# Router logits computed directly with tokens on the output partitions, replacing the transposed partial products and their recombination

A Trainium2 kernel in raw Bass, reviewed for correctness before it was run.

## The reference

~~~python
import jax, jax.numpy as jnp
from jax import lax
import numpy as np
D_MODEL = 1024
BATCH = 1
SEQ = 256
DEPTH = 1
CONV_WIDTH = 512
CONV_KERNEL = 3
N_HEADS = 8
HEAD_DIM = 64
ATTN_WIDTH = N_HEADS * HEAD_DIM
MOBA_BLOCK = 256
MOBA_TOPK = 3
QUERY_CHUNK = 32
N_GROUPS = 4
EXPERTS_PER_GROUP = 8
N_EXPERTS = N_GROUPS * EXPERTS_PER_GROUP
EXPERT_TOPK = 2
D_EXPERT = 256
LN_EPS = 1e-5
IN_COLS = 3 * CONV_WIDTH + 3 * ATTN_WIDTH + 2 * D_MODEL
SPLITS = [CONV_WIDTH, 2 * CONV_WIDTH, 3 * CONV_WIDTH,
          3 * CONV_WIDTH + ATTN_WIDTH, 3 * CONV_WIDTH + 2 * ATTN_WIDTH,
          3 * CONV_WIDTH + 3 * ATTN_WIDTH, 3 * CONV_WIDTH + 3 * ATTN_WIDTH + D_MODEL]
kernel_name = 'hybrid_conv_moba_hmoe'
def layer_norm(x, g, b):
    xf = x.astype(jnp.float32)
    mu = jnp.mean(xf, axis=-1, keepdims=True)
    var = jnp.mean(jnp.square(xf - mu), axis=-1, keepdims=True)
    return ((xf - mu) * lax.rsqrt(var + LN_EPS) * g + b).astype(x.dtype)
def causal_depthwise_conv(u, w):
    return lax.conv_general_dilated(
        u, w[:, None, :].astype(u.dtype), window_strides=(1,),
        padding=[(CONV_KERNEL - 1, 0)], dimension_numbers=('NWC', 'WIO', 'NWC'),
        feature_group_count=u.shape[-1])
def alibi_slopes():
    return jnp.asarray(2.0 ** (-8.0 * np.arange(1, N_HEADS + 1) / N_HEADS), jnp.float32)
def moba_attention(q, k, v, slopes):
    nb_, h_, s_, hd = q.shape
    s_pad = -(-s_ // MOBA_BLOCK) * MOBA_BLOCK
    pad = ((0, 0), (0, 0), (0, s_pad - s_), (0, 0))
    nblk = s_pad // MOBA_BLOCK
    kb = jnp.pad(k, pad).reshape(nb_, h_, nblk, MOBA_BLOCK, hd)
    vb = jnp.pad(v, pad).reshape(nb_, h_, nblk, MOBA_BLOCK, hd)
    kmean = jnp.mean(kb, axis=3)
    topk = min(MOBA_TOPK, nblk)
    n_chunks = s_ // QUERY_CHUNK
    qc = q.reshape(nb_, h_, n_chunks, QUERY_CHUNK, hd).transpose(2, 0, 1, 3, 4)
    scale = HEAD_DIM ** -0.5
    bidx = jnp.arange(nb_)[:, None, None, None]
    hidx = jnp.arange(h_)[None, :, None, None]
    offs = jnp.arange(MOBA_BLOCK)
    blk_ids = jnp.arange(nblk)
    def chunk_step(args):
        ci, qi = args
        t = ci * QUERY_CHUNK + jnp.arange(QUERY_CHUNK)
        own = (ci * QUERY_CHUNK) // MOBA_BLOCK
        gate = jnp.einsum('bhqd,bhnd->bhqn', qi, kmean).astype(jnp.float32)
        gate = jnp.where(blk_ids < own, gate, -jnp.inf)
        _, sel = lax.top_k(gate, topk)
        sel_valid = sel < own
        k_sel = kb[bidx, hidx, sel]
        v_sel = vb[bidx, hidx, sel]
        pos_past = sel[..., None] * MOBA_BLOCK + offs
        s_past = jnp.einsum('bhqd,bhqnkd->bhqnk', qi, k_sel).astype(jnp.float32) * scale
        s_past = s_past - slopes[:, None, None, None] * (t[:, None, None] - pos_past)
        s_past = jnp.where(sel_valid[..., None], s_past, -jnp.inf)
        k_own = lax.dynamic_slice_in_dim(kb, own, 1, axis=2)[:, :, 0]
        v_own = lax.dynamic_slice_in_dim(vb, own, 1, axis=2)[:, :, 0]
        pos_own = own * MOBA_BLOCK + offs
        s_own = jnp.einsum('bhqd,bhkd->bhqk', qi, k_own).astype(jnp.float32) * scale
        s_own = s_own - slopes[:, None, None] * (t[:, None] - pos_own)
        s_own = jnp.where(pos_own <= t[:, None], s_own, -jnp.inf)
        scores = jnp.concatenate(
            [s_past.reshape(nb_, h_, QUERY_CHUNK, topk * MOBA_BLOCK), s_own], axis=-1)
        p = jax.nn.softmax(scores, axis=-1).astype(v.dtype)
        p_past = p[..., :topk * MOBA_BLOCK].reshape(nb_, h_, QUERY_CHUNK, topk, MOBA_BLOCK)
        p_own = p[..., topk * MOBA_BLOCK:]
        return (jnp.einsum('bhqnk,bhqnkd->bhqd', p_past, v_sel)
                + jnp.einsum('bhqk,bhkd->bhqd', p_own, v_own))
    out = lax.map(chunk_step, (jnp.arange(n_chunks), qc))
    return out.transpose(1, 2, 0, 3, 4).reshape(nb_, h_, s_, hd)
def hybrid_mixer(x, w_in, conv_w, w_out_conv, w_out_attn, w_o, slopes):
    nb_, s_, _ = x.shape
    proj = jnp.einsum('bsd,dc->bsc', x, w_in)
    c_b, c_c, c_x, q, k, v, g_a, g_b = jnp.split(proj, SPLITS, axis=-1)
    y_conv = jnp.einsum('bsc,cd->bsd', c_b * causal_depthwise_conv(c_c * c_x, conv_w), w_out_conv)
    heads = lambda z: z.reshape(nb_, s_, N_HEADS, HEAD_DIM).transpose(0, 2, 1, 3)
    o = moba_attention(heads(q), heads(k), heads(v), slopes)
    o = o.transpose(0, 2, 1, 3).reshape(nb_, s_, ATTN_WIDTH)
    y_attn = jnp.einsum('bsc,cd->bsd', o, w_out_attn)
    y = jax.nn.sigmoid(g_a) * y_conv + jax.nn.sigmoid(g_b) * y_attn
    return jnp.einsum('bsd,de->bse', y, w_o)
def hierarchical_moe(x, w_router_group, w_router_expert, w_gate, w_up, w_down):
    nb_, s_, d_ = x.shape
    xt = x.reshape(-1, d_)
    g_prob = jax.nn.softmax((xt @ w_router_group).astype(jnp.float32), axis=-1)
    g_top_p, g_top = lax.top_k(g_prob, 1)
    e_logits = (xt @ w_router_expert).astype(jnp.float32).reshape(-1, N_GROUPS, EXPERTS_PER_GROUP)
    e_in_group = jnp.take_along_axis(e_logits, g_top[:, :, None], axis=1)[:, 0]
    e_top_logit, e_top = lax.top_k(e_in_group, EXPERT_TOPK)
    gate = g_top_p * jax.nn.softmax(e_top_logit, axis=-1)
    expert_id = g_top * EXPERTS_PER_GROUP + e_top
    combine = jnp.sum(jax.nn.one_hot(expert_id, N_EXPERTS, dtype=jnp.float32)
                      * gate[..., None], axis=1)
    h = (jax.nn.silu(jnp.einsum('td,edf->tef', xt, w_gate))
         * jnp.einsum('td,edf->tef', xt, w_up)
         * combine[..., None].astype(x.dtype))
    return jnp.einsum('tef,efd->td', h, w_down).reshape(nb_, s_, d_)
def setup_inputs(seed: int = 0) -> dict:
    key = jax.random.key(seed)
    ks = jax.random.split(key, 16)
    beta = (8.0 * DEPTH) ** -0.25
    nrm = lambda k, shape, sc: jax.random.normal(k, shape, jnp.float32) * sc
    ones = lambda n: jnp.ones((n,), jnp.float32)
    col_scale = jnp.concatenate([
        ones(CONV_WIDTH), ones(CONV_WIDTH), beta * ones(CONV_WIDTH),
        ones(ATTN_WIDTH), ones(ATTN_WIDTH), beta * ones(ATTN_WIDTH), ones(2 * D_MODEL)])
    return {
        'x': nrm(ks[0], (BATCH, SEQ, D_MODEL), 1.0),
        'w_in': nrm(ks[1], (DEPTH, D_MODEL, IN_COLS), D_MODEL ** -0.5) * col_scale,
        'conv_w': nrm(ks[2], (DEPTH, CONV_KERNEL, CONV_WIDTH), CONV_KERNEL ** -0.5),
        'w_out_conv': nrm(ks[3], (DEPTH, CONV_WIDTH, D_MODEL), beta * CONV_WIDTH ** -0.5),
        'w_out_attn': nrm(ks[4], (DEPTH, ATTN_WIDTH, D_MODEL), beta * ATTN_WIDTH ** -0.5),
        'w_o': nrm(ks[5], (DEPTH, D_MODEL, D_MODEL), beta * D_MODEL ** -0.5),
        'ln1_g': 1.0 + nrm(ks[6], (DEPTH, D_MODEL), 0.02),
        'ln1_b': nrm(ks[7], (DEPTH, D_MODEL), 0.02),
        'w_router_group': nrm(ks[8], (DEPTH, D_MODEL, N_GROUPS), D_MODEL ** -0.5),
        'w_router_expert': nrm(ks[9], (DEPTH, D_MODEL, N_EXPERTS), D_MODEL ** -0.5),
        'w_gate': nrm(ks[10], (DEPTH, N_EXPERTS, D_MODEL, D_EXPERT), beta * D_MODEL ** -0.5),
        'w_up': nrm(ks[11], (DEPTH, N_EXPERTS, D_MODEL, D_EXPERT), beta * D_MODEL ** -0.5),
        'w_down': nrm(ks[12], (DEPTH, N_EXPERTS, D_EXPERT, D_MODEL), beta * D_EXPERT ** -0.5),
        'ln2_g': 1.0 + nrm(ks[13], (DEPTH, D_MODEL), 0.02),
        'ln2_b': nrm(ks[14], (DEPTH, D_MODEL), 0.02),
    }
def reference(x, w_in, conv_w, w_out_conv, w_out_attn, w_o, ln1_g, ln1_b,
              w_router_group, w_router_expert, w_gate, w_up, w_down, ln2_g, ln2_b):
    alpha = (2.0 * DEPTH) ** 0.25
    slopes = alibi_slopes()
    for l in range(DEPTH):
        mix = hybrid_mixer(x, w_in[l], conv_w[l], w_out_conv[l], w_out_attn[l], w_o[l], slopes)
        x = layer_norm(alpha * x + mix, ln1_g[l], ln1_b[l])
        ffn = hierarchical_moe(x, w_router_group[l], w_router_expert[l], w_gate[l], w_up[l], w_down[l])
        x = layer_norm(alpha * x + ffn, ln2_g[l], ln2_b[l])
    return x
_drawn_inputs = setup_inputs
def setup_inputs(seed=0):
    import zlib
    import numpy as np
    out = dict(_drawn_inputs(seed))
    spreads = {}
    factors = {'ln1_b': 2.755, 'ln2_g': 7.51, 'ln2_b': 7.873, 'ln1_g': 2.675}
    for name, (base, spread) in spreads.items():
        noise = np.random.default_rng([zlib.crc32(name.encode()), seed]).standard_normal(out[name].shape)
        drawn = base * np.exp(spread * noise) if base else spread * noise
        out[name] = __import__('jax').numpy.asarray(drawn.astype(out[name].dtype))
    for name, factor in factors.items():
        out[name] = (out[name] * factor).astype(out[name].dtype)
    return out
~~~

## The kernel before

This version passed the check below.

Parts that the change does not touch are left out, as marked.

~~~python
import numpy as np
import concourse.bass as bass
from concourse import mybir
from contextlib import ExitStack
F32 = mybir.dt.float32
F32R = mybir.dt.float32r
BF16 = mybir.dt.bfloat16
I32 = mybir.dt.int32
ALU = mybir.AluOpType
ACT = mybir.ActivationFunctionType
AX = mybir.AxisListType
P = 128
SEQ, DM = 256, 1024
TT = SEQ // P
KC = DM // P
CW, AW = 512, 512
CC = CW // P
NH, HD = 8, 64
NG, EPG, DE = 4, 8, 256
NE = NG * EPG
FC = DE // P
QE = 4
NQ = NE // QE
SLOTS = P // QE
NL = NG + NE
EPS = 1e-5
ALPHA = 2.0 ** 0.25
SCALE = HD ** -0.5
MASKED = -1e30
MAX_ROUNDS = NQ + TT * SEQ // SLOTS
N_CONSTS = 11
N_SMALL = 16 * 7
FAR = 1000000
COL_B, COL_C, COL_X, COL_Q, COL_K, COL_V = (CW * i for i in range(6))
COL_GA = 3 * CW + 3 * AW
COL_GB = COL_GA + DM
GRP = 2 * P
NRAW, NSPL = 2, 4
HALF = 512
X1_PARTS = TT
Y_PIECES = ((4, 0, HALF), (5, HALF, HALF + HALF // 2), (6, HALF + HALF // 2, DM))
NY = len(Y_PIECES)
WARM_X, WARM_UNIT, WARM_NORM = 4, 4, 4
WARM_ROUND = 4, 3
WARM_LAST = 2, 4, 6
WARM_ROUTE = 9
KHALF = KC // 2
KPARTS = ((0, 1), (1, 2), (2, KHALF), (KHALF, 6), (6, KC))
XG_BANK = 4, 7, 5, 4, 7
GATE_PARTS = ((0, 2), (2, KHALF), (KHALF, KC))
NK = len(KPARTS)
def hybrid_block(nc, x, w_in, conv_w, w_out_conv, w_out_attn, w_o, ln1_g, ln1_b,
# ... lines 53 to 68 left out
    with ctx:
        def sb(name, shape, dt=F32, where=ctx):
            return where.enter_context(nc.sbuf_tensor(name, shape, dt))
        def sem(name):
            return ctx.enter_context(nc.semaphore(name))
# ... lines 74 to 100 left out
        gu0 = sb("gu0", [P, QE, 2, KC, DE])
        dn_scope = ExitStack()
        qT = sb("qT", [P, CC, SEQ], where=dn_scope)
        kT = sb("kT", [P, CC, SEQ], where=dn_scope)
# ... lines 105 to 117 left out
        convw = sb("convw", [P, CC, 3], where=dn_scope)
        dn_scope.close()
        dn = sb("dn", [P, QE, FC, DM])
        zx_scope = ExitStack()
        zx = sb("zx", [P, TT, DM], where=zx_scope)
        zx_scope.close()
        x1T_scope = ExitStack()
        sb("x1T_gap", [P, 5 * KC * DE], where=x1T_scope)
        x1T = sb("x1T", [P, KC, SEQ], where=x1T_scope)
        x1T_scope.close()
        mix_scope = ExitStack()
        xh = sb("xh", [P, KC, SEQ], F32R, mix_scope)
        xl = sb("xl", [P, KC, SEQ], F32R, mix_scope)
# ... lines 131 to 133 left out
        wl = sb("wl", [P, NSPL, KC * P], F32R, mix_scope)
        mix_scope.close()
        gu1 = sb("gu1", [P, QE, 2, KC, DE])
        z_scope = ExitStack()
        zh = sb("zh", [P, CC, SEQ], F32R, z_scope)
        zl = sb("zl", [P, CC, SEQ], F32R, z_scope)
        z_scope.close()
        dn_z_scope = ExitStack()
        dn_z = sb("dn_z", [P, FC, DM], where=dn_z_scope)
        dn_z_scope.close()
        lng = sb("lng", [P, DM])
        lnb = sb("lnb", [P, DM])
        o_scope = ExitStack()
        oh = sb("oh", [P, CC, SEQ], F32R, o_scope)
        ol = sb("ol", [P, CC, SEQ], F32R, o_scope)
        o_scope.close()
        dn_o_scope = ExitStack()
        dn_o = sb("dn_o", [P, FC, DM], where=dn_o_scope)
        dn_o_scope.close()
        ln_row = sb("ln_row", [P, 2, DM])
        y_scope = ExitStack()
        yh = sb("yh", [P, 2, SEQ], F32R, y_scope)
        yl = sb("yl", [P, 2, SEQ], F32R, y_scope)
        y_scope.close()
        lT_scope = ExitStack()
        lT = sb("lT", [P, TT, P], where=lT_scope)
        lT_scope.close()
        xg_scope = ExitStack()
        xg = sb("xg", [P, KC, P], where=xg_scope)
        xg_scope.close()
        h_scope = ExitStack()
        hs = sb("hs", [P, DE], where=h_scope)
        sb("h_gap", [P, DM - DE - FC * P], where=h_scope)
        hT = sb("hT", [P, FC, P], where=h_scope)
        h_scope.close()
        ys = sb("ys", [P, DM])
        comb_scope = ExitStack()
        hot = sb("hot", [P, TT, 2, NE], BF16, comb_scope)
        part = sb("part", [P, TT, NE], where=comb_scope)
        share = sb("share", [P, 2, TT, NG + 1], where=comb_scope)
        comb_scope.close()
        sg_scope = ExitStack()
        sg = sb("sg", [P, DE], where=sg_scope)
        sg_scope.close()
        yt1_scope = ExitStack()
        yt1 = sb("yt1", [P, SEQ], where=yt1_scope)
        yt1_scope.close()
        put = sb("put", [P, SEQ])
        raw1_scope = ExitStack()
        raw1 = sb("raw1", [P, KC * GRP], where=raw1_scope)
        raw1_scope.close()
        x1p = sb("x1p", [P, TT, KC, P])
        sig_scope = ExitStack()
        sig = sb("sig", [P, 2, 2 * SEQ], where=sig_scope)
        sig_scope.close()
        offs_scope = ExitStack()
        offs = sb("offs", [P, TT, NL], where=offs_scope)
        sb("offs_gap", [P, DM - TT * NL], where=offs_scope)
        route_scope = ExitStack()
        wr_scope = ExitStack()
        wr = sb("wr", [P, KC, 2 * NL], where=wr_scope)
        rsum_b = sb("rsum_b", [P, 2 * NL], where=wr_scope)
        wr_scope.close()
        rt_scope = ExitStack()
        rt = sb("rt", [P, 4, TT, NL], where=rt_scope)
        top = sb("top", [P, TT, 8], where=rt_scope)
        top_id = sb("top_id", [P, TT, 8], mybir.dt.uint32, rt_scope)
        passed = sb("passed", [P, MAX_ROUNDS + 1, NQ], where=rt_scope)
        chosen = sb("chosen", [P, TT, NE], BF16, rt_scope)
        quad_f = sb("quad_f", [P, MAX_ROUNDS + 1], where=rt_scope)
        rounds_i = sb("rounds_i", [P, 1, 16], I32, rt_scope)
        sb("rt_gap", [P, 55], where=rt_scope)
        before = sb("before", [P, P], BF16, route_scope)
        ones_b = sb("ones_b", [P, P], BF16, route_scope)
        zeros_b = sb("zeros_b", [P, P], BF16, route_scope)
        expert_id = sb("expert_id", [P, NE], mybir.dt.uint32, route_scope)
        group_key = sb("group_key", [P, NG], where=route_scope)
        round_id = sb("round_id", [P, MAX_ROUNDS + 1], where=route_scope)
        neg_mean = sb("neg_mean", [P, TT], where=route_scope)
        rounds_f = sb("rounds_f", [P, 4, 16], where=route_scope)
        both = sb("both", [P, NL], where=route_scope)
        route_scope.close()
        rt_scope.close()
        offs_scope.close()
        dn_r = sb("dn_r", [P, FC, DM])
        bank = [ctx.enter_context(nc.psum_tensor(f"bank{i}", [P, HALF], F32)) for i in range(8)]
        gu = [gu0, gu1]
        raw = [raw0, raw1]
        yt = [yt0, yt1]
        dn_early = [dn_z, dn_o, dn_x, dn_r]
        NE_EARLY = len(dn_early)
        result = gu0[:, 0, 0, :, :].rearrange("p k c -> p (k c)").rearrange("p (t d) -> p t d", t=TT)
        spare = gu0[:, 0, 1, :, :].rearrange("p k c -> p (k c)")
        scaled, less_scaled, centred = (spare[:, i * HALF:(i + 1) * HALF] for i in range(3))
        by_rstd, by_mean = (gu0[:, 1, i, 0, 0:TT * P].rearrange("p (t s) -> p t s", t=TT) for i in range(2))
        e_in, e_out = share[:, 0, :, :], share[:, 1, :, :]
# ... lines 230 to 275 left out
        yh_done = sem("yh_done")
        yl_done = sem("yl_done")
        dve_link = sem("dve_link")
        nmax_done = sem("nmax_done")
        moment_done = sem("moment_done")
        rstd_done = sem("rstd_done")
        z_sb = [sem(f"z_sb{t}") for t in range(TT)]
        neg_mean_done = sem("neg_mean_done")
        x1p_done = sem("x1p_done")
        acc_done = sem("acc_done")
        wrb_done = sem("wrb_done")
        bias_ps = sem("bias_ps")
        bias_read = sem("bias_read")
        x1_done = sem("x1_done")
        x1T_ps = sem("x1T_ps")
        parts_ps = sem("parts_ps")
        lT_done = sem("lT_done")
        logit_ps = sem("logit_ps")
        gexp_in = sem("gexp_in")
        gexp_done = sem("gexp_done")
        routed = sem("routed")
        chosen_done = sem("chosen_done")
        offs_read = sem("offs_read")
        rank_ps = sem("rank_ps")
        rank_read = sem("rank_read")
        rounds_done = sem("rounds_done")
        quads_done = sem("quads_done")
        y_link = sem("y_link")
        rstd2_done = sem("rstd2_done")
        scaled_done = sem("scaled_done")
        centred_done = sem("centred_done")
        diag_done = sem("diag_done")
# ... lines 308 to 325 left out
        added = sem("added")
        phase_a = ([("q", 0), ("q", 1), ("k", 0), ("k", 1), ("v", 0), ("v", 1)]
                   + [(n, c) for c in range(CC // 2) for n in ("cc", "cx", "cb")])
        lead = [("ga", 0), ("gb", 0), ("ca", 0)]
        NA = len(phase_a)
        PB = NA + len(lead)
        JP = KC // 2
        START = {"q": COL_Q, "k": COL_K, "v": COL_V, "cc": COL_C, "cx": COL_X, "cb": COL_B,
                 "ga": COL_GA, "gb": COL_GB}
        sequence = (phase_a + lead
                    + [x for j in range(JP - 1) for x in (("ga", j + 1), ("gb", j + 1), ("ca", j + 1), ("wo", j))]
                    + [("wo", JP - 1)])
        UNITS = 2 * len(sequence)
        U0 = 2 * PB
        UPJ = 8
        APART_AT = P // 2
        AHEAD = NSPL - 2
        UA = 12
        LAST_PROBS = UA + 3 * CC
        assert UPJ % NSPL == 0 and UNITS == U0 + UPJ * (JP - 1) + 2
        def unit(n):
            return sequence[n // 2][0], 2 * sequence[n // 2][1] + n % 2
        def evacuated(n):
            mine = ("q", "k", "v", "cc")
            on_act = unit(n)[0] in mine
            return on_act, sum((unit(m)[0] in mine) == on_act for m in range(n + 1))
        block = ctx.enter_context(nc.Block())
        @block.sync
        def _(sp):
            def load_pair(slot, kind, idx, first=False):
                s = raw_in[slot]
# ... lines 357 to 426 left out
                        load_dn_early(2)
            n = len(sequence) - 1
            sp.wait_ge(lo_done, 2 * (n - NRAW + 1))
            load_pair(n % NRAW, *sequence[n])
            sp.wait_ge(unit_done, UNITS - 6)
            load_gu(1, 1, [0], parts=[1])
            sp.wait_ge(lo_done, UNITS - 2)
            load_gu(1, 1, [1], parts=[0])
            sp.wait_ge(unit_done, UNITS - 4)
            load_dn_early(0)
            load_dn_early(1)
            sp.wait_ge(unit_done, UNITS - 2)
            load_gu(1, 1, [2, 3], parts=[0])
            sp.wait_ge(acc_done, 2 * TT)
            load_gu(1, 1, [3], parts=[1])
            sp.wait_ge(parts_ps, TT)
            load_gu(1, 1, [2], parts=[1])
            sp.wait_ge(offs_read, TT)
            load_dn_early(3, slice(0, 1))
            sp.wait_ge(x1p_done, TT)
            load_gu(1, 1, [0], parts=[0])
            def through(q):
                return sp.value_load(bounds[0:1, bass.ds(q, 1)], min_val=1, max_val=MAX_ROUNDS)
            sp.wait_ge(rounds_done, 1)
            over = through(1)
            for i, (lo, hi) in enumerate(GATE_PARTS):
                ks = slice(lo, hi)
                sp.wait_ge(gate_ps[i], over)
                sp.dma_start(gu0[:, :, 0, ks, :], wg_v[:, 2 * QE:3 * QE, ks, :]).then_inc(gate2_in, 16)
                if i == 0:
                    sp.wait_ge(quads_done, 1)
# ... lines 458 to 489 left out
        def _(pool):
            linked = [0]
            def link(ins):
                linked[0] += 1
                ins.then_inc(pool_link, 1)
                pool.wait_ge(pool_link, linked[0])
            def const(ins):
                ins.then_inc(consts, 1)
            link(pool.memset(ident[:, :], 0.0))
            pool.affine_select(out=ident[:, :], in_=ident[:, :], compare_op=ALU.not_equal, fill=1.0,
                               base=0, pattern=[[-1, P]], channel_multiplier=1).then_inc(ident_done, 1)
            link(pool.iota(dist[:, 0, :], pattern=[[1, P]], base=0, channel_multiplier=-1,
                           allow_small_or_imprecise_dtypes=True))
            link(pool.affine_select(out=dist[:, 0, :], in_=dist[:, 0, :], compare_op=ALU.is_ge,
                                    fill=MASKED, base=0, pattern=[[-1, P]], channel_multiplier=1))
            const(pool.iota(dist[:, 1, :], pattern=[[1, P]], base=-P, channel_multiplier=-1,
                            allow_small_or_imprecise_dtypes=True))
            const(pool.tensor_copy(dist[:, 2, :], dist[:, 0, :]))
            link(pool.memset(before[:, :], 1.0))
# ... lines 509 to 522 left out
            for dst, src in ((convw[:, :, 0], convw_v[:, :, 0]), (convw[:, :, 1], convw_v[:, :, 1]),
                             (convw[:, :, 2], convw_v[:, :, 2]), (gcol[:, :], gcol_v), (bcol[:, :], bcol_v),
                             (wrg[:, :, :], wrg_v), (wre[:, :, :], wre_v)):
                pool.dma_start(dst, src, allow_slow_non_contiguous=True).then_inc(small_in, 16)
            pool.wait_ge(consts, N_CONSTS)
            for t in range(TT):
# ... lines 529 to 539 left out
            for t in range(TT):
                into = x1n[:, t, :].rearrange("q (p k) -> q k p", k=KC)
                link(pool.tensor_tensor(into, x1p[:, t, :, :], by_chunk[0], ALU.mult))
                pool.tensor_tensor(into, into, by_chunk[1], ALU.add).then_inc(x1_done, 1)
            pool.wait_ge(x1_done, X1_PARTS)
            for i, v in enumerate((ln2_g, ln2_b)):
# ... lines 546 to 554 left out
        def _(act):
# ... lines 556 to 600 left out
            for n in range(2):
                for h in range(2):
                    act.wait_ge(first_in[h], 16)
                    ks = slice(h * KC // 2, (h + 1) * KC // 2)
                    ins = act.activation(wh[:, n, :].rearrange("p (k c) -> p k c", k=KC)[:, ks, :],
                                         raw0[:, :].rearrange("p (k c) -> p k c", k=KC)
                                         [:, ks, n * P:(n + 1) * P], ACT.Copy)
                    ins.then_inc(hi_done if h else first_hi, 1)
            for n in range(U0):
                kind, c = unit(n)
# ... lines 611 to 699 left out
            for t in range(TT):
                act.wait_ge(rstd2_done, t + 1)
                act.activation(by_rstd[:, t, :], ident[:, :], ACT.Copy, scale=rstd[:, t:t + 1]).then_inc(diag_done, 1)
                if t == 0:
                    act.wait_ge(diag_done, 1)
# ... lines 705 to 712 left out
        def _(dve):
            linked = [0]
            def link(ins):
                linked[0] += 1
                ins.then_inc(dve_link, 1)
                dve.wait_ge(dve_link, linked[0])
            def low(n, j=None):
# ... lines 720 to 726 left out
            def attention(i):
                c = i // 3
                if i % 3 == 0 and c < CC:
                    for j in range(2):
# ... lines 731 to 733 left out
                        dve.scalar_tensor_tensor(
                            sc[:, j, :, :], dist[:, :, :], float(2.0 ** (-8.0 * (2 * c + j + 1) / NH)),
                            bank[j][:, 0:3 * P].rearrange("p (b k) -> p b k", b=3),
                            ALU.mult, ALU.add).then_inc(score_sb, 1)
                    for j in range(2):
                        dve.wait_ge(score_sb, 2 * c + j + 1)
                        dve.tensor_reduce(nmax[:, j, 0:1], sc[:, j, 0, :], AX.X, ALU.max, negate=True)
                        dve.tensor_reduce(nmax[:, j, 1:2], sc[:, j, 1:3, :], AX.XY, ALU.max,
                                          negate=True).then_inc(nmax_done, 1)
                if i % 3 == 1 and c < CC:
                    dve.wait_ge(exp_done, 2 * c + 2)
# ... lines 745 to 763 left out
            for n in range(2):
                for h in range(2):
                    dve.wait_ge(hi_done if h else first_hi, n + 1)
                    ks = slice(h * KC // 2, (h + 1) * KC // 2)
                    ins = dve.tensor_tensor(wl[:, n, :].rearrange("p (k c) -> p k c", k=KC)[:, ks, :],
                                            raw0[:, :].rearrange("p (k c) -> p k c", k=KC)
                                            [:, ks, n * P:(n + 1) * P],
                                            wh[:, n, :].bitcast(F32).rearrange("p (k c) -> p k c", k=KC)[:, ks, :],
                                            ALU.subtract)
                    ins.then_inc(lo_done if h else first_lo, 1)
            for n in range(2, NSPL):
                low(n)
            def scale_router():
                dve.wait_ge(consts, N_CONSTS)
                dve.wait_ge(small_in, N_SMALL)
                dve.tensor_tensor(both[:, :], ident[:, 0:NL], ident[:, APART_AT:APART_AT + NL], ALU.add)
                for v, cols in ((wrg, slice(0, NG)), (wre, slice(NG, NL))):
                    for w, o in ((gcol, 0), (bcol, NL)):
                        ins = dve.tensor_tensor(wr[:, :, o + cols.start:o + cols.stop], v[:, :, :],
                                                w[:, :].unsqueeze(2).to_broadcast([P, KC, cols.stop - cols.start]),
                                                ALU.mult)
                link(ins)
                dve.tensor_reduce(rsum_b[:, :], wr[:, :, :].rearrange("p k c -> p c k"), AX.X,
                                  ALU.add).then_inc(wrb_done, 1)
            for n in range(U0):
                kind, c = unit(n)
                src = bank[4 + n % 2][:, 0:SEQ]
                u, cv = u_t[:, c % 2, :], cv_t[:, c % 2, :]
                if n == 8:
                    scale_router()
                if UA <= n < U0 - 2 and kind != "cb":
# ... lines 795 to 806 left out
                if kind == "cx":
                    dve.wait_ge(evac_v, evacuated(n)[1])
                    link(dve.tensor_scalar(cv, u[:, 2:], convw[:, c, 2:3], None, ALU.mult))
                    link(dve.scalar_tensor_tensor(cv, u[:, 1:1 + SEQ], convw[:, c, 1:2], cv,
                                                  ALU.mult, ALU.add))
                    link(dve.scalar_tensor_tensor(cv, u[:, 0:SEQ], convw[:, c, 0:1], cv,
                                                  ALU.mult, ALU.add))
                if n + NSPL < U0 + AHEAD:
                    low(n + NSPL)
# ... lines 816 to 820 left out
            def y_chunk(j, m, done):
# ... lines 822 to 826 left out
                dve.tensor_tensor(yt[m][:, :], sig[:, m, 0:SEQ], sig[:, m, SEQ:2 * SEQ],
                                  ALU.add).then_inc(y_done, 1)
            def y_low(j, m):
                dve.wait_ge(yh_done, 2 * j + m + 1)
# ... lines 831 to 834 left out
            def add_x(t, h):
                dve.wait_ge(unit_done, U0 + UPJ)
                dve.scalar_tensor_tensor(bank[2 * t + h][:, :], x1[:, t, h * HALF:(h + 1) * HALF], ALPHA,
                                         bank[2 * t + h][:, :], ALU.mult, ALU.add).then_inc(seeded, 1)
            for j in range(JP - 1):
                for i in range(UPJ):
# ... lines 841 to 849 left out
            def variance(t):
                link(dve.bn_aggr(moments[:, t, :], stats[:, t, :, :]))
                dve.tensor_scalar(moments[:, t, 1:2], moments[:, t, 1:2], EPS, None,
                                  ALU.add).then_inc(moment_done, 1)
            dve.wait_ge(bias_ps, 1)
            dve.tensor_copy(rsum_b[:, :], bank[4][:, 0:2 * NL]).then_inc(bias_read, 1)
            for t in range(TT):
                dve.wait_ge(z_sb[t], 1)
                dve.bn_stats(stats[:, t, 0, :], zx[:, t, 0:HALF])
                dve.wait_ge(z_sb[t], 2)
                link(dve.bn_stats(stats[:, t, 1, :], zx[:, t, HALF:DM]))
                variance(t)
            dve.wait_ge(rstd_done, 2)
            dve.scalar_tensor_tensor(neg_mean[:, :], moments[:, :, 0], -1.0, rstd[:, :],
                                     ALU.mult, ALU.mult).then_inc(neg_mean_done, 1)
            def take_parts(t):
                dve.wait_ge(parts_ps, t + 1)
                dve.tensor_copy(lT[:, t, :], bank[4 + t][:, 0:P]).then_inc(lT_done, 1)
            take_parts(0)
            dve.wait_ge(neg_mean_done, 1)
            dve.wait_ge(bias_read, 1)
            for t in range(TT):
                ins = dve.scalar_tensor_tensor(offs[:, t, :], rsum_b[:, 0:NL], neg_mean[:, t:t + 1],
                                               rsum_b[:, NL:2 * NL], ALU.mult, ALU.add)
            take_parts(1)
            link(ins)
            def over(v, n):
                return v.unsqueeze(2).to_broadcast([P, TT, n])
            def first_max(v, key, n, top, eq, hot, scratch, op=ALU.is_equal):
                link(dve.tensor_reduce(top, v, AX.X, ALU.max))
                for t in range(TT):
                    ins = dve.scalar_tensor_tensor(eq[:, t, :], v[:, t, :], top[:, t:t + 1], key,
                                                   ALU.is_ge, ALU.mult)
                link(ins)
                link(dve.tensor_reduce(scratch, eq, AX.X, ALU.max))
                link(dve.tensor_tensor(hot, eq, over(scratch, n), op))
            logit = rt[:, 0, :, :]
            gl, el = logit[:, :, 0:NG], logit[:, :, NG:NL]
            masked = rt[:, 1, :, 0:NE]
            hot1, hot2, top1, top2 = hot[:, :, 0, :], hot[:, :, 1, :], top[:, :, 0], top[:, :, 1]
            geq, gother = (rt[:, i, 0, 0:TT * NG].rearrange("p (t g) -> p t g", g=NG) for i in (2, 3))
            gtop, tmp, gsum, w1, w2 = (rs[:, i, :] for i in range(5))
            dve.wait_ge(logit_ps, 1)
            for t in range(TT):
                ins = dve.scalar_tensor_tensor(logit[:, t, :], bank[4][:, t * NL:(t + 1) * NL],
                                               rstd[:, t:t + 1], offs[:, t, :], ALU.mult, ALU.add
                                               ).then_inc(offs_read, 1)
            dve.wait_ge(offs_read, TT)
            first_max(gl, group_key[:, :], NG, gtop, geq, gother, tmp, ALU.not_equal)
            link(dve.scalar_tensor_tensor(masked.rearrange("p t (g e) -> p t g e", g=NG),
                                          gother.unsqueeze(3).to_broadcast([P, TT, NG, EPG]), MASKED,
                                          el.rearrange("p t (g e) -> p t g e", g=NG), ALU.mult, ALU.add))
            for t in range(TT):
                ins = dve.max(top[:, t, :], masked[:, t, :])
            link(ins)
            for t in range(TT):
                ins = dve.max_index(top_id[:, t, :], top[:, t, :], masked[:, t, :])
            link(ins)
            dve.tensor_tensor(hot[:, :, :, :], expert_id[:, :].unsqueeze(1).unsqueeze(1).to_broadcast(
                [P, TT, 2, NE]), top_id[:, :, 0:2].unsqueeze(3).to_broadcast([P, TT, 2, NE]),
                ALU.is_equal).then_inc(routed, 1)
            dve.wait_ge(routed, 1)
            dve.tensor_tensor(chosen[:, :, :], hot1, hot2, ALU.add).then_inc(chosen_done, 1)
            dve.tensor_tensor(e_in[:, :, 0:NG], gl, over(gtop, NG), ALU.subtract)
            dve.tensor_tensor(e_in[:, :, NG], top2, top1, ALU.subtract).then_inc(gexp_in, 1)
            dve.wait_ge(chosen_done, 1)
            dve.wait_ge(rank_ps, 1)
            ranks = bank[5][:, 0:TT * NE].rearrange("p (t n) -> p t n", t=TT)
            link(dve.scalar_tensor_tensor(rank[:, :, :], ranks, float(FAR), chosen[:, :, :], ALU.add, ALU.mult))
            counts = bank[5][0:1, TT * NE:(TT + 1) * NE].rearrange("p (q e) -> p q e", q=NQ)
            rf, ri = rounds_f[0:1, :, :], rounds_i[0:1, 0, 0:NQ]
# ... lines 921 to 928 left out
            dve.engine_nop().then_inc(rank_read, 1)
            link(dve.tensor_scalar(ri, rf[:, 0, NQ:2 * NQ], float(SLOTS - 1), None, ALU.add))
            link(dve.tensor_scalar(ri, ri, SLOTS.bit_length() - 1, None, ALU.logical_shift_right))
            link(dve.tensor_scalar(rf[:, 0, NQ:2 * NQ], ri, 1.0, None, ALU.max))
            for i in range(3):
                d = 1 << i
                link(dve.tensor_tensor(rf[:, i + 1, NQ:2 * NQ], rf[:, i, NQ:2 * NQ],
                                       rf[:, i, NQ - d:2 * NQ - d], ALU.add))
            dve.tensor_scalar(bounds[0:1, NQ + 1:NQ + 2], rf[:, 3, 2 * NQ - 1:2 * NQ], -1.0, None, ALU.add)
            dve.tensor_copy(bounds[0:1, 0:NQ + 1], rf[:, 3, NQ - 1:2 * NQ]).then_inc(rounds_done, 1)
            n_c = MAX_ROUNDS + 1
            link(dve.tensor_tensor(passed[0:1, :, :], round_id[0:1, :].unsqueeze(2).to_broadcast([1, n_c, NQ]),
                                   rf[:, 3, NQ:2 * NQ].unsqueeze(1).to_broadcast([1, n_c, NQ]), ALU.is_ge))
            link(dve.tensor_reduce(quad_f[0:1, :], passed[0:1, :, :], AX.X, ALU.add))
            dve.tensor_scalar(quad_of[0:1, :], quad_f[0:1, :], float(NQ - 1), None, ALU.min).then_inc(quads_done, 1)
            def take_gathered(n):
                for i in range(3, NK):
                    dve.wait_ge(xg_ps, NK * n - (NK - 1) + i)
                    lo = KPARTS[i][0]
                    for k in range(*KPARTS[i]):
                        dve.tensor_scalar(xg[:, k, :], bank[XG_BANK[i]][:, (k - lo) * P:(k - lo + 1) * P],
                                          gcol[:, k:k + 1], bcol[:, k:k + 1], ALU.mult, ALU.add).then_inc(xg_v, 1)
            dve.wait_ge(gexp_done, 1)
            link(dve.tensor_reduce(gsum, e_out[:, :, 0:NG], AX.X, ALU.add))
            link(dve.scalar_tensor_tensor(w1, e_out[:, :, NG], 1.0, gsum, ALU.add, ALU.mult))
            link(dve.reciprocal(w1, w1))
            link(dve.tensor_tensor(w2, w1, e_out[:, :, NG], ALU.mult))
# ... lines 956 to 958 left out
            def weigh_slots(n, quad):
# ... lines 960 to 964 left out
                dve.tensor_scalar(rank[:, :, bass.ds(quad * QE, QE)], rank[:, :, bass.ds(quad * QE, QE)],
                                  float(-SLOTS), None, ALU.add).then_inc(round_link, 1)
            def compute(c, coming):
                dve.wait_ge(sg_done, c + 1)
# ... lines 969 to 1009 left out
            def finish(t, h):
                cols = slice(h * HALF, (h + 1) * HALF)
                dve.scalar_tensor_tensor(result[:, t, cols], result[:, t, cols], rstd[:, t:t + 1], lnb[:, cols],
                                         ALU.mult, ALU.add).then_inc(result_done[t][h], 1)
            dve.wait_ge(moment_done, 2 * TT)
            link(centre(result[:, 0, HALF:DM], 0, 1))
# ... lines 1016 to 1021 left out
        def _(pe):
# ... lines 1023 to 1066 left out
            def add_residual():
                for t in range(TT):
                    for h in range(2):
                        pe.matmul(bank[2 * t + h][:, :], ident[:, :], x1n[:, t, h * HALF:(h + 1) * HALF],
                                  start=False, stop=True, skip_group_check=True).then_inc(added, 1)
            def branches(n, j, m):
                pe.wait_ge(lo_done, UPJ * j + n + 1)
# ... lines 1074 to 1078 left out
            def attention(i):
# ... lines 1080 to 1089 left out
                if i % 3 == 0 and c < CC:
# ... lines 1091 to 1095 left out
                    for j in range(2):
                        hp = slice(HD * j, HD * (j + 1))
                        pe.matmul(bank[j][:, P:3 * P], qT[hp, c, P:SEQ], kT[hp, c, :],
                                  start=True, stop=True).then_inc(score_ps, 1)
                if i % 3 == 2 and 1 <= c <= CC:
                    d = c - 1
# ... lines 1102 to 1127 left out
            for n in range(U0):
# ... lines 1129 to 1165 left out
                if n == LAST_PROBS:
                    attention(n - UA)
            def merge(j, m, at, final=False):
                n = U0 + at + m
                pe.wait_ge(lo_done, UPJ * j + n + 1)
                pe.wait_ge(yl_done, 2 * j + m + 1)
                s = n % NSPL
                for t in range(TT):
                    for h in range(2):
                        for i, (v, w) in enumerate(((yh, wh), (yh, wl), (yl, wh))):
                            mm = pe.matmul(bank[2 * t + h][:, :], v[:, m, t * P:(t + 1) * P],
                                           w[:, s, h * HALF:(h + 1) * HALF],
                                           start=(j == 0 and m == 0 and i == 0), stop=True, skip_group_check=True)
                        if final:
                            mm.then_inc(acc_done, 1)
# ... lines 1181 to 1193 left out
                    pe.wait_ge(seeded, 2 * TT)
                for m in range(2):
                    merge(j, m, 6)
            pe.wait_ge(sig_done, 2 * JP)
            pe.wait_ge(wrb_done, 1)
            pe.matmul(bank[4][:, 0:2 * NL], ones[:, :], rsum_b[:, :], start=True, stop=True).then_inc(bias_ps, 1)
            for m in range(2):
                merge(JP - 1, m, 0, m == 1)
            def transpose_tile(t):
                pe.wait_ge(z_sb[t], 2)
                for k in range(KC):
                    mm = pe.transpose(bank[4 + 2 * t + k // 4][:, (k % 4) * P:(k % 4 + 1) * P],
                                      zx[:, t, k::KC], ident[:, :])
                    if k % 4 == 3:
                        mm.then_inc(x1T_ps, 1)
            def logit_parts(t):
                for k in range(KC):
                    if t and k % KHALF == 0:
                        pe.wait_ge(bank_free[6 + k // KHALF], 1)
                    at = APART_AT * (k % 2)
                    mm = pe.matmul(bank[4 + t][at:at + NL, 0:P], wr[:, k, 0:NL], x1T[:, k, t * P:(t + 1) * P],
                                   start=(k < 2), stop=(k >= KC - 2), skip_group_check=True)
                mm.then_inc(parts_ps, 1)
            def logits(t):
                pe.wait_ge(lT_done, t + 1)
                return pe.matmul(bank[4][:, t * NL:(t + 1) * NL], lT[:, t, :], both[:, :],
                                 start=True, stop=True, skip_group_check=True)
            pe.wait_ge(bias_read, 1)
            transpose_tile(0)
            transpose_tile(1)
            for b in (4, 5):
                pe.wait_ge(bank_free[b], 1)
            logit_parts(0)
            logit_parts(1)
            logits(0)
            logits(1).then_inc(logit_ps, 1)
            pe.wait_ge(moment_done, TT)
            zero_sums()
            stay_warm(WARM_ROUTE)
            pe.wait_ge(routed, 1)
            for n, tiles in enumerate(([(before, 0)], [(ones_b, 0), (before, 1)], [(ones_b, 0), (ones_b, 1)])):
                for w, t in tiles:
                    for i in range(2):
                        mm = pe.matmul(bank[5][:, n * NE:(n + 1) * NE], w[:, :], hot[:, t, i, :],
                                       start=((w, t) == tiles[0] and i == 0), stop=((w, t) == tiles[-1] and i == 1))
            mm.then_inc(rank_ps, 1)
            def gather(c, parts):
                for i in parts:
                    lo, hi = KPARTS[i]
                    if i >= 3:
                        pe.wait_ge(xg_a, KHALF * c + i - 2)
# ... lines 1245 to 1258 left out
            def dn_of(q, e):
                if (q, e) == (3, 0):
                    return dn_r
                return dn_early[e] if q == 1 else dn[:, e, :, :]
            def quad(q, first, half, loads, last_quad):
                    w = gu[half]
                    end = pe.alloc_register(f"end{q}")
                    with pe.Fori(first, end) as c:
# ... lines 1267 to 1331 left out
                        def scatter(i, tiles=range(TT)):
# ... lines 1333 to 1336 left out
                            for t in tiles:
                                pe.matmul(bank[2 * t + lo // HALF][:, lo % HALF:lo % HALF + hi - lo],
                                          put[:, t * P:(t + 1) * P], ys[:, lo:hi], start=False, stop=True,
                                          skip_group_check=True).then_inc(added, 1)
                        if last_quad:
                            down(0, [0])
# ... lines 1343 to 1370 left out
            pe.matmul(bank[4][:, :], by_mean[:, 0, :], less_scaled, start=False, stop=True,
                      skip_group_check=True).then_inc(normed_ps[0], 1)
            pe.wait_ge(diag_done, 3)
            pe.wait_ge(centred_done, 1)
            pe.matmul(bank[7][:, :], by_rstd[:, 1, :], centred, start=False, stop=True,
                      skip_group_check=True).then_inc(normed_ps[1], 1)
_INS = ['x', 'w_in', 'conv_w', 'w_out_conv', 'w_out_attn', 'w_o', 'ln1_g', 'ln1_b',
        'w_router_group', 'w_router_expert', 'w_gate', 'w_up', 'w_down', 'ln2_g', 'ln2_b']
def kernel(**inputs):
# ... lines 1380 to 1385 left out
    for name in _INS:
        a = _np.ascontiguousarray(inputs[name])
        arrays[f"in_{name}"] = a
        args.append(nc.dram_tensor(f"in_{name}", a.shape, _mybir.dt.from_np(a.dtype),
                                   kind="ExternalInput").ap())
    args.append(nc.dram_tensor("out_0", (1, SEQ, DM), _mybir.dt.float32, kind="ExternalOutput").ap())
# ... lines 1392 to 1395 left out
~~~

## The change

The router logits were formed as two transposed partial products per token tile, copied to SBUF by the Vector engine and recombined by a second matmul. The change makes the transposed activations the stationary operand and the scaled router weights the moving operand. Each tile's eight K-chunks then accumulate straight into `bank[4 + t][:, 0:NL]`. This removes `lT`, `both`, two semaphores and a round trip between engines, and it lets the Vector engine finish tile 0's logits while the TensorEngine works on tile 1.

~~~diff
--- before.py
+++ after.py
@@ -154,11 +154,8 @@
         y_scope = ExitStack()
         yh = sb("yh", [P, 2, SEQ], F32R, y_scope)
         yl = sb("yl", [P, 2, SEQ], F32R, y_scope)
         y_scope.close()
-        lT_scope = ExitStack()
-        lT = sb("lT", [P, TT, P], where=lT_scope)
-        lT_scope.close()
         xg_scope = ExitStack()
         xg = sb("xg", [P, KC, P], where=xg_scope)
         xg_scope.close()
         h_scope = ExitStack()
@@ -210,9 +207,8 @@
         group_key = sb("group_key", [P, NG], where=route_scope)
         round_id = sb("round_id", [P, MAX_ROUNDS + 1], where=route_scope)
         neg_mean = sb("neg_mean", [P, TT], where=route_scope)
         rounds_f = sb("rounds_f", [P, 4, 16], where=route_scope)
-        both = sb("both", [P, NL], where=route_scope)
         route_scope.close()
         rt_scope.close()
         offs_scope.close()
         dn_r = sb("dn_r", [P, FC, DM])
@@ -287,10 +283,8 @@
         bias_ps = sem("bias_ps")
         bias_read = sem("bias_read")
         x1_done = sem("x1_done")
         x1T_ps = sem("x1T_ps")
-        parts_ps = sem("parts_ps")
-        lT_done = sem("lT_done")
         logit_ps = sem("logit_ps")
         gexp_in = sem("gexp_in")
         gexp_done = sem("gexp_done")
         routed = sem("routed")
@@ -337,9 +331,8 @@
                     + [("wo", JP - 1)])
         UNITS = 2 * len(sequence)
         U0 = 2 * PB
         UPJ = 8
-        APART_AT = P // 2
         AHEAD = NSPL - 2
         UA = 12
         LAST_PROBS = UA + 3 * CC
         assert UPJ % NSPL == 0 and UNITS == U0 + UPJ * (JP - 1) + 2
@@ -438,9 +431,9 @@
             sp.wait_ge(unit_done, UNITS - 2)
             load_gu(1, 1, [2, 3], parts=[0])
             sp.wait_ge(acc_done, 2 * TT)
             load_gu(1, 1, [3], parts=[1])
-            sp.wait_ge(parts_ps, TT)
+            sp.wait_ge(logit_ps, TT)
             load_gu(1, 1, [2], parts=[1])
             sp.wait_ge(offs_read, TT)
             load_dn_early(3, slice(0, 1))
             sp.wait_ge(x1p_done, TT)
@@ -775,9 +768,8 @@
                 low(n)
             def scale_router():
                 dve.wait_ge(consts, N_CONSTS)
                 dve.wait_ge(small_in, N_SMALL)
-                dve.tensor_tensor(both[:, :], ident[:, 0:NL], ident[:, APART_AT:APART_AT + NL], ALU.add)
                 for v, cols in ((wrg, slice(0, NG)), (wre, slice(NG, NL))):
                     for w, o in ((gcol, 0), (bcol, NL)):
                         ins = dve.tensor_tensor(wr[:, :, o + cols.start:o + cols.stop], v[:, :, :],
                                                 w[:, :].unsqueeze(2).to_broadcast([P, KC, cols.stop - cols.start]),
@@ -861,18 +853,13 @@
                 variance(t)
             dve.wait_ge(rstd_done, 2)
             dve.scalar_tensor_tensor(neg_mean[:, :], moments[:, :, 0], -1.0, rstd[:, :],
                                      ALU.mult, ALU.mult).then_inc(neg_mean_done, 1)
-            def take_parts(t):
-                dve.wait_ge(parts_ps, t + 1)
-                dve.tensor_copy(lT[:, t, :], bank[4 + t][:, 0:P]).then_inc(lT_done, 1)
-            take_parts(0)
             dve.wait_ge(neg_mean_done, 1)
             dve.wait_ge(bias_read, 1)
             for t in range(TT):
                 ins = dve.scalar_tensor_tensor(offs[:, t, :], rsum_b[:, 0:NL], neg_mean[:, t:t + 1],
                                                rsum_b[:, NL:2 * NL], ALU.mult, ALU.add)
-            take_parts(1)
             link(ins)
             def over(v, n):
                 return v.unsqueeze(2).to_broadcast([P, TT, n])
             def first_max(v, key, n, top, eq, hot, scratch, op=ALU.is_equal):
@@ -888,11 +875,11 @@
             masked = rt[:, 1, :, 0:NE]
             hot1, hot2, top1, top2 = hot[:, :, 0, :], hot[:, :, 1, :], top[:, :, 0], top[:, :, 1]
             geq, gother = (rt[:, i, 0, 0:TT * NG].rearrange("p (t g) -> p t g", g=NG) for i in (2, 3))
             gtop, tmp, gsum, w1, w2 = (rs[:, i, :] for i in range(5))
-            dve.wait_ge(logit_ps, 1)
             for t in range(TT):
-                ins = dve.scalar_tensor_tensor(logit[:, t, :], bank[4][:, t * NL:(t + 1) * NL],
+                dve.wait_ge(logit_ps, t + 1)
+                dve.scalar_tensor_tensor(logit[:, t, :], bank[4 + t][:, 0:NL],
                                                rstd[:, t:t + 1], offs[:, t, :], ALU.mult, ALU.add
                                                ).then_inc(offs_read, 1)
             dve.wait_ge(offs_read, TT)
             first_max(gl, group_key[:, :], NG, gtop, geq, gother, tmp, ALU.not_equal)
@@ -1205,29 +1192,22 @@
                     mm = pe.transpose(bank[4 + 2 * t + k // 4][:, (k % 4) * P:(k % 4 + 1) * P],
                                       zx[:, t, k::KC], ident[:, :])
                     if k % 4 == 3:
                         mm.then_inc(x1T_ps, 1)
-            def logit_parts(t):
+            def logits(t):
                 for k in range(KC):
                     if t and k % KHALF == 0:
                         pe.wait_ge(bank_free[6 + k // KHALF], 1)
-                    at = APART_AT * (k % 2)
-                    mm = pe.matmul(bank[4 + t][at:at + NL, 0:P], wr[:, k, 0:NL], x1T[:, k, t * P:(t + 1) * P],
-                                   start=(k < 2), stop=(k >= KC - 2), skip_group_check=True)
-                mm.then_inc(parts_ps, 1)
-            def logits(t):
-                pe.wait_ge(lT_done, t + 1)
-                return pe.matmul(bank[4][:, t * NL:(t + 1) * NL], lT[:, t, :], both[:, :],
-                                 start=True, stop=True, skip_group_check=True)
+                    mm = pe.matmul(bank[4 + t][:, 0:NL], x1T[:, k, t * P:(t + 1) * P], wr[:, k, 0:NL],
+                                   start=(k == 0), stop=(k == KC - 1))
+                mm.then_inc(logit_ps, 1)
             pe.wait_ge(bias_read, 1)
             transpose_tile(0)
             transpose_tile(1)
             for b in (4, 5):
                 pe.wait_ge(bank_free[b], 1)
-            logit_parts(0)
-            logit_parts(1)
             logits(0)
-            logits(1).then_inc(logit_ps, 1)
+            logits(1)
             pe.wait_ge(moment_done, TT)
             zero_sums()
             stay_warm(WARM_ROUTE)
             pe.wait_ge(routed, 1)
~~~

## The check

The check is the build for the chip, then a run in the instruction-level simulator with its race detector on. The run must end, and the outputs must be finite and agree with the reference within bounds. The ways it can end:

A. it passes
B. a data race: two accesses to the same memory (SBUF, PSUM or DRAM) that nothing orders, a PSUM bank conflict among them
C. a semaphore race: a wait that different increments can meet, or an increment or clear that is not ordered with a wait and can change what the wait sees
D. deadlock or hang: instructions wait on each other for ever, whether the build finds the cycle, the simulator stops, or the run times out
E. NaN or inf turns up in an output or on the way
F. wrong values: finite, but they differ from the reference by more than the check allows
G. a read of memory that was never written or still holds another tile's data, or an access out of bounds
H. the build refuses the kernel: no space, an operand or instruction that the hardware rules do not allow, or a check of the builder such as low-precision accumulation
I. the chip stops the program with an error

## The review, before the run

**SBUF shared by `wr` and `rt` (least trust).** `wr_scope` closes before `rt` is allocated, so `rt` starts at the address of `wr`. The sizes confirm that this overlay is planned.
- `wr` and `rsum_b` take 576 + 72 = 648 floats per partition.
- `rt`, `top`, `top_id`, `passed`, `chosen`, `quad_f` and `rounds_i` take 288 + 16 + 16 + 200 + 32 + 25 + 16 = 593. `rt_gap` adds 55, which gives 648 again.

`logit = rt[:, 0, :, :]`, so `logit[:, 0, :]` covers floats 0–35 of that region. `wr[:, 0, 0:NL]` is also floats 0–35, because each `wr` row has 2·NL = 72 columns.

PE reads `wr[:, k, 0:NL]` in both `logits(0)` and `logits(1)`. `mm.then_inc(logit_ps, 1)` fires at the end of each, so value 1 means only that tile 0 is done. DVE now runs `dve.wait_ge(logit_ps, t + 1)`, and at t = 0 that value lets it write floats 0–35. The k = 0 matmul of `logits(1)` still has to read those floats.

PE does not wait for that write, and DVE does not wait for that read. `logits(1)` first waits on `bank_free[6]`, which can delay the read further and does nothing to hold DVE back. `offs_read` and `routed` come after the write.

The old code was ordered. All PE reads of `wr` were in `logit_parts`, and the single `logit_ps` increment came after `logits(1)`, behind both of those in PE order. The write for t = 1 covers floats 36–71 after `logit_ps` reaches 2, so it is safe.

**PSUM banks.**
- `logits(0)` overwrites transpose data in bank 4 after `bank_free[4]` and `bank_free[5]`. `logits(1)` overwrites bank 5 under the same waits and takes `bank_free[6]` and `bank_free[7]` before the x1T halves it reads.
- Each bank holds one accumulation group, with `start=(k == 0)` and `stop=(k == KC - 1)`. No second group opens in it meanwhile.
- DVE can read bank 4 while PE writes bank 5. These are different banks, so there is no collision.
- The rank matmuls overwrite bank 5 after `routed`, which follows both `offs_read` increments, so the read of the tile 1 logits comes first.
- The bodies of `stay_warm` and `zero_sums` are not shown. They run before `routed`, so a write by either to bank 4 or 5 would be a second exposure.

**Semaphore counts.** `logit_ps` gets exactly 2. DVE waits for 1 and 2, and SP waits for `TT` = 2. `offs_read` still gets 2. Every visible use of `parts_ps`, `lT_done`, `both` and `APART_AT` is gone.

**x1T against the prefetch.** `x1T` lies 5·KC·DE floats into the space of `gu1`, which is expert 2, part 1. `load_gu(1, 1, [2], parts=[1])` now waits for `logit_ps` at 2, after the last x1T read. Safe.

**offs against dn_r.** `offs` fills the first 1024-float half of `dn_r` together with its gap. `load_dn_early(3, slice(0, 1))` still waits for both `offs_read` increments. Safe.

**Allocation.** `lT` had its own closed scope, and `both` was last in `route_scope`. Removing them moves no other tensor.

**Shapes and numerics.** lhsT is [128, 128 tokens] and rhs is [128, 36], so the output is [tokens, NL]. The Trainium skill's TensorE page defines a matmul as `lhsT.T @ rhs`, which matches. The feature order `k::KC` is unchanged. fp32 accumulation over eight chunks replaces two partial sums and an exact 0/1 recombination, which is harmless. Each DVE logit op has one PSUM tensor input.

**DVE order.** The `link(ins)` on the second `offs` write still precedes the logit ops. Dropping the `take_parts` waits exposes nothing else that is visible. `offs` overlays `sig`, whose last use is far upstream of `rstd_done`.

If the detector missed the overlap, the values would depend on timing. If DVE wrote first on a chip, the tile 1 logits would use tile 0 logits as the k = 0 weights.

A 0.06, B 0.87, C 0.01, D 0.01, E 0.005, F 0.025, G 0.01, H 0.005, I 0.005

Forecast: B

## The result

The version failed with a data race.

~~~text
RaceCondition: Single-core race (core 0)
WRITE(rt) without proper synchronization with prior op READ(wr) which is PE instruction #1354, but this WRITE is only synchronized with PE instructions through #1353.
Prior Instruction I-2980 :  PE Matmult wait:S[bank_free6]>=1 out=[dt.float32@bank5_set:[[512, 128], [1, 36]]] in=[dt.float32@wr_set:[[576, 128], [1, 36]], dt.float32@x1T_set+128:[[2048, 128], [1, 128]]] start_tensor_calc=True stop_tensor_calc=False tile_size=(128, 128) tile_position=(0, 0) 
Current Instruction I-1232 : DVE TensorScalarPtr wait:S[logit_ps]>=1 out=[dt.float32@rt_set:[[288, 128], [1, 36]]] in=[dt.float32@bank4_set:[[512, 128], [1, 36]], dt.float32@rstd_set:[[2, 128], [1, 1]], dt.float32@offs_set:[[72, 128], [1, 36]]] op0=AluOpType.mult reverse0=False op1=AluOpType.add reverse1=False apply_transpose=False is_tensor_scalar_addr=False is_scalar_tensor_tensor=True is_tensor_tensor_scan=False negate_second_output=False  update:S[offs_read]++1
~~~

## The repair

A later version passed the same check. Against the failing version:

~~~diff
--- before.py
+++ after.py
@@ -870,20 +870,20 @@
                 link(ins)
                 link(dve.tensor_reduce(scratch, eq, AX.X, ALU.max))
                 link(dve.tensor_tensor(hot, eq, over(scratch, n), op))
             logit = rt[:, 0, :, :]
             gl, el = logit[:, :, 0:NG], logit[:, :, NG:NL]
             masked = rt[:, 1, :, 0:NE]
             hot1, hot2, top1, top2 = hot[:, :, 0, :], hot[:, :, 1, :], top[:, :, 0], top[:, :, 1]
             geq, gother = (rt[:, i, 0, 0:TT * NG].rearrange("p (t g) -> p t g", g=NG) for i in (2, 3))
             gtop, tmp, gsum, w1, w2 = (rs[:, i, :] for i in range(5))
+            dve.wait_ge(logit_ps, TT)
             for t in range(TT):
-                dve.wait_ge(logit_ps, t + 1)
                 dve.scalar_tensor_tensor(logit[:, t, :], bank[4 + t][:, 0:NL],
                                                rstd[:, t:t + 1], offs[:, t, :], ALU.mult, ALU.add
                                                ).then_inc(offs_read, 1)
             dve.wait_ge(offs_read, TT)
             first_max(gl, group_key[:, :], NG, gtop, geq, gother, tmp, ALU.not_equal)
             link(dve.scalar_tensor_tensor(masked.rearrange("p t (g e) -> p t g e", g=NG),
                                           gother.unsqueeze(3).to_broadcast([P, TT, NG, EPG]), MASKED,
                                           el.rearrange("p t (g e) -> p t g e", g=NG), ALU.mult, ALU.add))
             for t in range(TT):
~~~

## Why

**The fault.** `wr` and `rt` share SBUF. `wr_scope.close()` comes before `rt = sb("rt", [P, 4, TT, NL], where=rt_scope)`, so `rt` is placed where `wr` was. The first 36 floats of both are therefore the same bytes: `rt[:, 0, 0, :]`, which is `logit[:, 0, :]`, and `wr[:, 0, 0:NL]`.

In the failing version PE runs `logits(0)` and then `logits(1)`, each eight matmuls over k. Each matmul reads `wr[:, k, 0:NL]`, and each call ends with `mm.then_inc(logit_ps, 1)`. A count of 1 therefore means that tile 0's reads are finished. It says nothing about tile 1's reads.

DVE runs `dve.wait_ge(logit_ps, t + 1)`. On trip t = 0 it waits for 1 and then writes `logit[:, 0, :]`, floats 0–35. The k = 0 matmul of `logits(1)` reads those same floats as its moving operand, and nothing orders the two.

**The message.** The current instruction is the DVE write, with `wait:S[logit_ps]>=1` and output `rt_set` of 36 columns. That is trip t = 0.

The prior instruction is a PE matmul that reads `wr_set` with 36 columns. Four details place it at k = 0 of `logits(1)`:
- Its output is `bank5`, which is `bank[4 + t]` at t = 1.
- Its other input starts at `x1T_set+128`, the second token tile with k = 0.
- `start_tensor_calc=True` is `start=(k == 0)`.
- `wait:S[bank_free6]>=1` is the wait that `if t and k % KHALF == 0` issues at k = 0.

It is PE #1354, and the write is ordered only through #1353. That fits the last matmul of `logits(0)`, which carries the first increment.

Only this one pair collides among the logit writes. Later matmuls of `logits(1)` read `wr` rows k ≥ 1, from float 72 upward. The trip t = 1 write covers floats 36–71 and waits for 2. The other `rt` writes follow `dve.wait_ge(offs_read, TT)`, which needs both trips.

In the earlier version the only `logit_ps` increment sat on the second recombination matmul. PE had issued every `wr` read of `logit_parts` before it, so one wait for 1 covered them all.

**The repair.** `dve.wait_ge(logit_ps, TT)` moves ahead of the loop and replaces the per-tile wait. The second increment is attached to the k = 7 matmul of `logits(1)`. The Trainium skill's PSUM page says that matmuls start and complete in program order and that an increment attached to an engine instruction fires on its completion. Count 2 therefore comes after the last read of `wr`.

This cures the race: the write now truly follows the read. The cost is that DVE no longer starts tile 0's logits while PE works on tile 1.

The repair touches nothing else. The new matmul form, the two increments of `logit_ps`, the SP wait at `TT`, and the removal of `lT`, `both`, `parts_ps` and `lT_done` all remain in the version that passed. None of them needed undoing.

**What is not settled.** The run stopped at the race, so it does not show what values would result. Giving `logit[:, 0, :]` space apart from `wr` should also remove this pair and keep the overlap. That is not run, and the layout may not have the room.

## On a chip

It could do harm on a chip: PE and DVE are independent engines, and the code orders neither access after the other. If DVE wrote first, the k = 0 matmul of tile 1 would use tile 0's logits as router weights, giving tile 1 wrong logits and possibly wrong experts with no error. This rests on the code and on the Trainium skill's "The Big Picture" page, which calls unsynchronised concurrent access to one memory a real hazard; how often DVE would win the race is not shown.

## The review in hindsight

The review found the fault and chose the right letter. The deciding step was to lay `rt` over `wr` by counting floats (648 against 593 + 55). It then asked what `logit_ps` at 1 proves: "value 1 means only that tile 0 is done". From there it named the exact pair in the tool's message, the trip t = 0 write and the k = 0 matmul of `logits(1)`. It also noted that the `bank_free[6]` wait holds PE back and does not hold DVE.

It rightly cleared the t = 1 write, the `gu1` prefetch and the `dn_r` load, all of which stand unchanged in the passing version. Its open worry about `stay_warm` and `zero_sums` writing bank 4 or 5 rested on bodies that are not printed. The passing repair leaves those calls as they were, and that version passed with the race detector on.

## What to carry to other kernels

When one wait for a whole phase is split into a wait per tile, list everything the old wait ordered, including the buffers that die at the end of the phase. Here the count guarded the PSUM result and also the last reads of `wr`, whose bytes the consumer's output reuses. In a kernel that overlays scopes by hand, look up what lived at the address of each early write. Then check that the semaphore value waited for comes after the last reader of the old tensor.
